# A change to a kernel

A Trainium2 kernel in raw Bass. Each change is traced through the code before it is run; then its result is given, and at the end why.

## The inputs

From the reference program:

~~~python
D_MODEL = 2048
BATCH = 1
SEQ = 256
DEPTH = 1
DEC_BATCH = 8
DEC_SEQ = 1
PAST_LEN = 2048
PAGE_SIZE = 128
D_MIX = D_MODEL
D_CONF = D_MIX // 2
D_LRU = D_MIX - D_CONF
N_CONF_GROUPS = 8
N_LRU_HEADS = 8
LRU_HEAD_DIM = D_LRU // N_LRU_HEADS
CONF_KERNEL = 31
LRU_CONV = 4
LRU_C = 8.0
N_GROUPS = 4
EXPERTS_PER_GROUP = 8
N_EXPERTS = N_GROUPS * EXPERTS_PER_GROUP
TOP_K = 2
D_EXPERT = D_MODEL // 4
D_PLE = 256
EPS = 1e-6
D_IN = 2 * D_CONF + 2 * D_LRU
kernel_name = "hybrid_conformer_rglru_hmoe_step"
~~~

The reference program's inputs, by name, type and shape:

~~~text
x_prompt: float32 [1, 256, 2048]
x_sample: float32 [8, 1, 2048]
state_conf_conv: float32 [1, 8, 30, 1024]
state_lru_conv: float32 [1, 8, 3, 1024]
state_lru_h: float32 [1, 8, 1024]
p_prompt: float32 [1, 1, 256, 256]
p_sample: float32 [1, 8, 1, 256]
norm1_g: float32 [1, 2048]
w_in: float32 [1, 2048, 4096]
b_in: float32 [1, 4096]
conf_dw_w: float32 [1, 31, 1024]
conf_dw_b: float32 [1, 1024]
conf_ln_g: float32 [1, 1024]
conf_ln_b: float32 [1, 1024]
lru_conv_w: float32 [1, 4, 1024]
lru_conv_b: float32 [1, 1024]
lru_wa: float32 [1, 8, 128, 128]
lru_ba: float32 [1, 8, 128]
lru_wx: float32 [1, 8, 128, 128]
lru_bx: float32 [1, 8, 128]
lru_lambda: float32 [1, 1024]
w_out: float32 [1, 2048, 2048]
norm2_g: float32 [1, 2048]
w_grp: float32 [1, 2048, 4]
b_grp: float32 [1, 4]
w_rt: float32 [1, 2048, 32]
b_rt: float32 [1, 32]
w_gate: float32 [1, 32, 2048, 512]
w_up: float32 [1, 32, 2048, 512]
w_down: float32 [1, 32, 512, 2048]
ple_norm_g: float32 [1, 2048]
w_ple: float32 [1, 256, 2048]
w_pg: float32 [1, 2048, 2048]
b_pg: float32 [1, 2048]
final_g: float32 [2048]
~~~

## The kernel

This version passes the check below. Parts that the changes do not touch are left out, as marked.

~~~python
import numpy as np
import concourse.bass as bass
from concourse import mybir
from concourse.alu_op_type import AluOpType as ALU
ACT = mybir.ActivationFunctionType
F32 = mybir.dt.float32
I32 = mybir.dt.int32
U32 = mybir.dt.uint32
AX = mybir.AxisListType.X
D = 2048
SEQ = 256
NB = 8
TOK = SEQ + NB
# ... lines 14 to 16 left out
E = 32
NG = 4
EG = E // NG
F = D // 4
DP = 256
EPS = 1e-6
P = 128
KD = D // P
TC = DC // P
ROWS = [P, P, NB]
NS = 12
CH_IN = 32
CH_OUT = 16
CH_PLE = 2
CH_FRONT = CH_IN + CH_OUT + CH_PLE
CH_EXP = 12
CH_PG0 = CH_FRONT + E * CH_EXP
WIN = 64
# ... lines 35 to 40 stand in the diff
V_N1, V_PN, V_BIN, V_BPG, V_DWB, V_LNG, V_LNB = 248, 264, 280, 312, 328, 336, 344
V_LW, V_LB, V_BA, V_BX, V_LAM, V_H0 = 352, 384, 392, 400, 408, 416
NV = 480
GROUP_COL = [0, 256, 512, 768, 2048, 2560, 3072, 3584]
UW = CK - 1 + TOK
LW = LK - 1 + TOK
CT_IN, CT_OUT, CT_PLE, CT_PG = 0, 32, 48, 64
def build(nc, a, o):
    top = [((nc.sbuf_base + 31) // 32) * 32]
    def region(size):
        at = top[0]
        top[0] += size
        assert top[0] <= nc.sbuf_usable_end, (top[0], nc.sbuf_usable_end)
        return at
    def place(name, shape, dt, at):
        return nc.alloc_sbuf_tensor_at(name, shape, dt, offset=at)
    def sem(name):
# ... lines 58 to 64 stand in the diff
    ring = place("ring", [P, NS, D], F32, r_ring)
    h = place("h", [P, 3, D], F32, r_h)
    U = place("U", [P, TC, UW], F32, r_big)
    at = r_big + TC * UW * 4
    mix = place("mix", [P, KD, TOK], F32, at)
    stage = place("stage", [P, 2, DC], F32, at)
    lstage = place("lstage", [P, DC], F32, at + 8192)
    vrow = place("vrow", [P, 5, P], F32, at + 12288)
    ptmp = place("ptmp", [P, 240], F32, at + 14848)
    at += KD * TOK * 4
    L = place("L", [P, TC, LW], F32, at)
    at += TC * LW * 4
    wr = place("wr", [P, KD, NG + E], F32, at)
    at += KD * (NG + E) * 4
    br = place("br", [P, NG + E], F32, at)
# ... lines 80 to 88 stand in the diff
    xdump = place("xdump", [P, 2, D], F32, r_xs)
    sdump = place("sdump", [P, 512], F32, r_xs + 12288)
    dg = place("dg", [P, 3, P], F32, r_xs + 16896)
    g1 = place("g1", [P, 3, D], F32, r_xs + 16896)
    lxc = place("lxc", [P, TC, TOK], F32, r_xs)
    wa = place("wa", [P, TC, P], F32, r_xs + 8448)
    wx = place("wx", [P, TC, P], F32, r_xs + 8448 + 4096)
    R = place("R", [P, 4, TOK], F32, r_xs + 16640)
    I = place("I", [P, 2, TOK], F32, r_xs + 20864)
    sc_out = place("sc_out", [P, DC], F32, r_xs)
    sl_out = place("sl_out", [P, DC], F32, r_xs + 4096)
    sh_out = place("sh_out", [P, DC], F32, r_xs + 8192)
# ... lines 101 to 115 stand in the diff
    vT = place("vT", [P, NV], F32, at + 1024)
    T = place("T", [P, 4, TOK], F32, at + 2944)
    pconv = place("pconv", [P, TC, NB], F32, at + 2944)
    sqp = place("sqp", [P, 3, 4], F32, r_const + 10560)
    g2n = place("g2n", [P, KD], F32, r_const + 10496)
    zeros = place("zeros", [P, 512], F32, at + 3200)
    sq = place("sq", [P, 2, TOK], F32, at + 7168)
    plru = place("plru", [P, TC, NB], F32, at + 7168)
    sg = place("sg", [P, TOK], F32, at + 9280)
    g2 = place("g2", [P, KD], F32, at + 10336)
    negc = place("negc", [P, TC], F32, at + 10400)
    ssum = place("ssum", [P, 4], F32, at + 10432)
    rstd = place("rstd", [P, 4], F32, at + 10464)
# ... lines 129 to 131 left out
    ra = at + 2944
    rsz = [0]
    def rt(name, shape, dt=F32):
        n = 4
        for s in shape[1:]:
            n *= s
        x = place(name, shape, dt, ra + rsz[0])
        rsz[0] += (n + 31) // 32 * 32
        assert rsz[0] <= 7392
# ... lines 141 to 146 stand in the diff
    gmx = rt("gmx", [P, 3, 8])
    gix = rt("gix", [P, 3, 8], U32)
    gf = rt("gf", [P, 3])
    gex = rt("gex", [P, 3, NG])
    gw = rt("gw", [P, 3])
    oh4 = rt("oh4", [P, 3, NG])
    el = rt("el", [P, 3, NG, EG])
    ein = rt("ein", [P, 3, EG])
# ... lines 155 to 161 left out
    cnt = rt("cnt", [P, E])
# ... lines 163 to 175 left out
    otabi = rt("otabi", [P, 2], I32)
    ps = nc.alloc_psum_tensor("ps", [P, 8, 512], F32)
    y_dram = nc.dram_tensor("y_sorted", (YROWS, D), F32, kind="Internal").ap()
    ov_dram = nc.dram_tensor("over_table", (MAX_OVER, 2), I32, kind="Internal").ap()
# ... lines 180 to 189 left out
    iotas_ready = sem("iotas_ready")
# ... lines 191 to 203 left out
    acc_full = sem("acc_full")
# ... lines 205 to 237 left out
    rx_ready = sem("rx_ready")
    logits_full = sem("logits_full")
    softmax_in = sem("softmax_in")
    softmax_out = sem("softmax_out")
    assigned = sem("assigned")
    ranks_full = sem("ranks_full")
    table_ready = sem("table_ready")
# ... lines 245 to 258 stand in the diff
    over_out = sem("over_out")
    over_free = sem("over_free")
    rows_back = [sem(f"rows_back{c}") for c in range(3)]
    h2_ready = sem("h2_ready")
    pg_ready = sem("pg_ready")
    prod_ready = sem("prod_ready")
    y_ready = sem("y_ready")
# ... lines 266 to 269 left out
    def chunk_view(n):
# ... lines 271 to 281 left out
        if n < CH_FRONT:
            v = a["w_ple"].rearrange("l (k p) c -> p (l k) c", p=P)
            return v[:, n - CH_FRONT + 2:n - CH_FRONT + 3, :], D
# ... lines 285 to 289 left out
    def used(n):
        if n < CH_IN + CH_OUT:
            if n % 4 == 3:
                return acc_full, n + 1
            return chunk_used, 3 * (n // 4) + n % 4 + 1
        if n < CH_FRONT:
            return acc_full, CT_PG
        m = n - CH_PG0
        if m % 4 == 3:
            return acc_full, CT_PG + m + 1
        return chunk_used, 3 * (CH_IN + CH_OUT) // 4 + 6 * E + 3 * (m // 4) + m % 4 + 1
    def used_expert(e, j):
        if j in (6, 7):
            return main["products"], e + 1
        if j == CH_EXP - 1:
            return main["down"], e + 1
# ... lines 306 to 315 left out
    def down_view(e, t):
        return a["w_down"].rearrange("l e (t p) d -> t p (l e) d", p=P)[t, :, bass.ds(e, 1), :]
    def expert_view(e, j):
        if j < 8:
            return (gate_v, up_v)[j % 2][:, bass.ds(e, 1), j // 2 * D:(j // 2 + 1) * D]
        return down_view(e, j - 8)
    @block.sync
    def _(sp):
        def load(n):
# ... lines 325 to 329 left out
            if w == 256:
                dst = ring[:, slot(n), :].rearrange("p (k h c) -> p k h c", c=w, h=2)
                for half in range(2):
                    sp.dma_start(dst[:, :, half, :], src[half]).then_inc(slot_loaded[slot(n)], 16)
# ... lines 334 to 337 left out
        sp.dma_start(h[0:NB, 2, :], a["x_sample"][:, 0, :]).then_inc(x_loaded[2], 16)
        sp.dma_start(h[:, 0, :], a["x_prompt"][0, 0:P, :]).then_inc(x_loaded[0], 16)
        for n, (dst, src) in enumerate(row_loads(a, vrow, stage, lstage, g2)):
# ... lines 341 to 350 left out
        with sp.Fori(1, E) as e:
# ... lines 352 to 356 left out
        n_over = sp.value_load(offs[0:1, 40:41], min_val=0, max_val=MAX_OVER)
        with sp.If(n_over > 0):
            sp.wait_ge(main["down"], E)
            with sp.Fori(0, n_over) as i:
                e = sp.value_load(ov_dram[bass.ds(i, 1), 0:1], min_val=0, max_val=E - 1)
# ... lines 362 to 374 left out
    def _(pool):
        pool.memset(ident[:, :], 0.0).then_inc(consts_ready, 1)
        pool.memset(ones[:, :], 1.0).then_inc(consts_ready, 1)
        pool.memset(U[:, :, 0:CK - 1], 0.0).then_inc(consts_ready, 1)
        pool.memset(L[:, :, 0:LK - 1], 0.0).then_inc(consts_ready, 1)
        pool.memset(zeros[:, :], 0.0).then_inc(zeros_ready, 1)
        pool.wait_ge(consts_ready, 4)
        pool.affine_select(out=ident[:, :], in_=ident[:, :], compare_op=ALU.not_equal, fill=1.0,
                           base=0, pattern=[[-1, P]], channel_multiplier=1).then_inc(consts_ready, 1)
        pool.dma_start(o["conf_sample"][0, :, 0:CK - 2, :], a["state_conf_conv"][0, :, 1:CK - 1, :])\
            .then_inc(state_out, 16)
        pool.dma_start(o["lru_sample"][0, :, 0:LK - 2, :], a["state_lru_conv"][0, :, 1:LK - 1, :])\
# ... lines 387 to 395 stand in the diff
        pool.wait_ge(tail_taken, 2)
        pool.dma_start(o["lru_prompt"][0, 0, :, :], sl_out[0:LK - 1, :]).then_inc(state_out, 16)
        pool.dma_start(o["lru_sample"][0, :, LK - 2, :], sl_out[LK - 1:LK - 1 + NB, :]).then_inc(state_out, 16)
        pool.wait_ge(tail_taken, 3)
        pool.dma_start(o["h_prompt"][0, :, :], sh_out[0:1, :]).then_inc(state_out, 16)
        pool.dma_start(o["h_sample"][0, :, :], sh_out[1:1 + NB, :]).then_inc(state_out, 16)
        pool.memset(tri[:, :], 1.0).then_inc(iotas_ready, 1)
        pool.wait_ge(iotas_ready, 1)
        pool.affine_select(out=tri[:, :], in_=tri[:, :], compare_op=ALU.is_gt, fill=0.0, base=0,
                           pattern=[[1, P]], channel_multiplier=-1).then_inc(iotas_ready, 1)
        pool.iota(i32r[:, :], [[1, E]], base=0, channel_multiplier=0,
                  allow_small_or_imprecise_dtypes=True).then_inc(iotas_ready, 1)
        pool.iota(win64[:, :], [[WIN, 4]], base=WIN, channel_multiplier=0,
                  allow_small_or_imprecise_dtypes=True).then_inc(iotas_ready, 1)
# ... lines 410 to 441 stand in the diff
                pool.indirect_dma_start(g[0:r, c, :], None, y_dram[:, :],
                                        bass.IndirectOffsetOnAxis(ap=rowix[0:r, q, c:c + 1], axis=0))\
                    .then_inc(rows_back[c], 16)
        pool.wait_ge(state_out, 16 * 8)
    @block.tensor
    def _(pe):
        def turn(out, src, r):
            if r == P:
                return pe.transpose(out, src, ident[:, :])
            return pe.matmul(out, src, ident[:, :], start=True, stop=True)
        def dense(n, chunk0, rhs, kt, wait_k=None):
            if CT_OUT <= n - 3 < CT_PLE:
# ... lines 454 to 456 left out
            for k in range(kt):
                if kt == KD:
                    ch, kk = chunk0 + k // 4, k % 4
                    w = ring[:, slot(ch), kk * 512 + (n % 4) * P:kk * 512 + (n % 4) * P + P]
                    first, done = n % 4 == 0 and kk == 0, n % 4 == 3 and kk == 3
                else:
                    ch = chunk0 + k
                    w = ring[:, slot(ch), (n - CT_PLE) * P:(n - CT_PLE + 1) * P]
                    first, done = n == CT_PLE, False
                if first:
# ... lines 467 to 469 left out
                mm = pe.matmul(ps[:, n % 3, 0:TOK], w, rhs[:, k, :], start=(k == 0), stop=(k == kt - 1))
                if done and k < kt - 1:
                    mm.then_inc(chunk_used, 1)
            mm.then_inc(acc_full, 1)
# ... lines 474 to 477 left out
        for b in range(5):
            w = widths[b]
            last = pe.transpose(ps[:, 7, c0:c0 + w], vrow[0:w, b, :], ident[0:w, 0:w])
            c0 += w
        last.then_inc(vec_turned, 1)
        def turn_states(first):
            if first == 0:
                pe.wait_ge(late_rows, 32)
            for j in range(first, first + 4):
# ... lines 487 to 489 left out
                pe.transpose(ps[:, b, 0:120], stage[0:120, 0, j * P:(j + 1) * P], ident[0:120, 0:120])
                pe.transpose(ps[:, b, 120:240], stage[0:120, 1, j * P:(j + 1) * P], ident[0:120, 0:120])\
                    .then_inc(state_turned, 1)
        def turn_lru_states():
            pe.wait_ge(vec_ready, 1)
            for j in range(TC):
                last = pe.transpose(ps[:, 7, j * 24:(j + 1) * 24], lstage[0:24, j * P:(j + 1) * P], ident[0:24, 0:24])
            last.then_inc(state_turned, 1)
        def turn_x(base, src, ready):
            pe.wait_ge(dg_ready, ready)
            for k in range(KD):
                if k >= 4:
                    if k % 2 == 0:
                        pe.wait_ge(xT_dve, base + k // 2 - 1)
                    else:
                        pe.wait_ge(xT_act, base + k // 2 - 1)
# ... lines 506 to 518 left out
        def mean():
            pe.wait_ge(conv_done, TC)
            for j in range(TC):
                mm = pe.matmul(ps[:, 6, 0:TOK], ones[:, :], mix[:, j, :], start=(j == 0), stop=(j == TC - 1))
            mm.then_inc(mean_full, 1)
        def var(p):
            pe.wait_ge(sq_ready, 2 * p + 2)
            for j in range(2 * p, 2 * p + 2):
                mm = pe.matmul(ps[:, 7, 0:TOK], ones[:, :], sq[:, j % 2, :], start=(j == 0), stop=(j == TC - 1))
            mm.then_inc(sq_used, 1)
# ... lines 529 to 560 left out
        def turn_tails(which):
# ... lines 562 to 564 left out
            for j in range(TC):
                src, r = [(U[:, j, SEQ:UW], CK - 1 + NB), (L[:, j, SEQ:LW], LK - 1 + NB), (htail[:, j, :], 1 + NB)][which]
                last = turn(ps[0:r, 5 + j // 4, (j % 4) * P:(j % 4 + 1) * P], src, r)
            last.then_inc(tail_turned, 1)
        def turn_router(m):
# ... lines 570 to 574 left out
            for c in range(3):
                r = ROWS[c]
                last = pe.transpose(ps[:, 6, c * P:c * P + r], h[0:r, c, m * P:(m + 1) * P], ident[0:r, 0:r])
            last.then_inc(r_turned, 1)
        def logits(m):
# ... lines 580 to 582 left out
            for c in range(3):
                r = ROWS[c]
                mm = pe.matmul(ps[0:r, 7, c * 64:c * 64 + NG + E], rxT[:, m % 3, c * P:c * P + r], wr[:, m, :],
                               start=(m == 0 and c == 0), stop=(m == KD - 1), skip_group_check=True)
            if m == KD - 1:
                mm.then_inc(logits_full, 1)
        for n in range(CT_OUT, CT_PLE):
# ... lines 590 to 599 left out
            if m in (8, 9):
# ... lines 601 to 606 left out
                for c in range(3):
                    r = ROWS[c]
                    last = pe.transpose(ps[:, 5, c * P:c * P + r], prow[0:r, c, k * P:(k + 1) * P], ident[0:r, 0:r])
                last.then_inc(p_turned, 1)
        turn_back(KD - 1, 0)
        logits(KD - 3)
        turn_router(KD - 2)
        logits(KD - 2)
# ... lines 615 to 621 stand in the diff
        for c in range(3):
            r = ROWS[c]
            for cc in range(c + 1):
                rr = ROWS[cc]
                pe.matmul(ps[0:r, 6, c * 64:c * 64 + E], ones[0:rr, 0:r] if cc < c else tri[0:r, 0:r],
                          asg[0:rr, cc, :], start=(cc == 0), stop=(cc == c))
        for c in range(3):
# ... lines 629 to 650 stand in the diff
                loaded(2 * j + 1)
                for kk in range(4):
                    k = 4 * j + kk
                    for part in range(2):
                        mm = pe.matmul(ps[part * WIN:(part + 1) * WIN, 0, :], xwin[:, k, :],
                                       ring[:, slots[2 * j + part], kk * F:(kk + 1) * F],
                                       start=(k == 0), stop=(k == KD - 1))
# ... lines 658 to 663 stand in the diff
                               ident[WIN:2 * WIN, WIN:2 * WIN], start=True, stop=True)
            mm.then_inc(sems["turned"], 1)
            pe.wait_ge(sems["hid"], i + 1)
            for t in range(4):
                loaded(8 + t)
                for b in range(2):
                    for half in range(2):
                        q = 2 * half + b
                        mm = pe.matmul(ps[half * WIN:(half + 1) * WIN, 2 + b, :], hid[:, t, :],
# ... lines 673 to 688 stand in the diff
                expert(i, extra, list(range(CH_EXP)), over_wait, False)
        turn_x(8, lambda c, k: h[0:ROWS[c], c, k * P:(k + 1) * P], 6)
        def wait_xT3(k):
            if k % 2 == 0:
                pe.wait_ge(xT_dve, 8 + k // 2 + 1)
            else:
                pe.wait_ge(xT_act, 8 + k // 2 + 1)
        def turn_prod(m):
# ... lines 697 to 703 left out
        for n in range(CT_PG, CT_PG + KD):
            dense(n, CH_PG0 + 4 * ((n - CT_PG) // 4), xT, KD, wait_xT3 if n == CT_PG else None)
            if n > CT_PG:
                turn_prod(n - CT_PG - 1)
        turn_prod(KD - 1)
    @block.scalar
    def _(act):
# ... lines 711 to 714 left out
        def link(ins):
            step(ins)
            act.wait_ge(act_order, order[0])
# ... lines 718 to 734 left out
        link(act.activation(spt[:, 0, :], spt[:, 0, :], ACT.Exp, scale=-1.0))
        step(act.activation(spt[:, 1, :], spt[:, 0, :], ACT.Ln, bias=ones[:, 0:1]))
        def take_xT(base, gain):
            for k in range(1, KD, 2):
                act.wait_ge(x_turned, 2 * base + k + 1)
                act.activation(xT[:, k, :], ps[:, 3 + k % 4, 0:TOK], ACT.Copy, scale=gain(k)).then_inc(xT_act, 1)
# ... lines 741 to 748 left out
        def quarter_squares(q, base, dump):
            act.wait_ge(h_added, base + 4 * q + 4)
# ... lines 751 to 758 left out
            if j >= 2:
                act.wait_ge(i_used, j - 1)
            act.activation(I[:, j % 2, :], ps[:, 4, 0:TOK], ACT.Sigmoid, bias=vT[:, V_BX + j:V_BX + j + 1])\
                .then_inc(gates_taken, 1)
        def decays(b):
            act.wait_ge(gates_taken, 4 * b + 4)
            act.wait_ge(vec_ready, 2)
# ... lines 766 to 772 stand in the diff
                last = act.activation(R[:, j, :], R[:, j, :], ACT.Exp, scale=negc[:, 4 * b + j:4 * b + j + 1])
            last.then_inc(tanh_ready, 1)
            act.wait_ge(z_ready, b + 1)
            act.activation(T[:, :, :], T[:, :, :], ACT.Sqrt, scale=-1.0).then_inc(beta_ready, 1)
        for n in range(CT_OUT):
            g, i = n // 4, n % 4
            col = V_BIN + GROUP_COL[g] // P + (i if g >= 4 else i % 2 + i // 2 * TC)
            bias = vT[:, col:col + 1]
            bank = ps[:, n % 3, 0:TOK]
            act.wait_ge(acc_full, n + 1)
# ... lines 783 to 812 left out
        for j in range(TC):
            act.wait_ge(scaled, j + 1)
            act.activation(mix[:, j, :], mix[:, j, :], ACT.Silu, scale=vT[:, V_LNG + j:V_LNG + j + 1],
                           bias=vT[:, V_LNB + j:V_LNB + j + 1]).then_inc(mixc_ready, 1)
        def take_router(m):
            act.wait_ge(r_turned, m + 1)
            act.activation(rxT[:, m % 3, :], ps[:, 6, 0:TOK], ACT.Copy, scale=g2n[:, m:m + 1]).then_inc(rx_ready, 1)
        for m in range(KD):
            n = CT_OUT + m
            act.wait_ge(acc_full, n + 1)
            if m >= 2:
                act.wait_ge(h_turned, m - 1)
            act.activation(hT[:, m % 2, :], ps[:, n % 3, 0:TOK], ACT.Copy).then_inc(hT_ready, 1)
# ... lines 826 to 829 left out
            if m in (9, 10):
                act.wait_ge(p_turned, m - 8)
                act.activation(pT[:, m - 9, :], ps[:, 5, 0:TOK], ACT.Copy).then_inc(pT_ready, 1)
        take_router(KD - 2)
        take_router(KD - 1)
        quarter_squares(3, 0, sdump)
        act.wait_ge(ms_ready, 2)
        act.activation(ssum[:, 0:3], ssum[:, 0:3], ACT.Sqrt).then_inc(root_ready, 1)
# ... lines 838 to 844 stand in the diff
            act.wait_ge(acc_full, n + 1)
            act.activation(pleT[:, m, :], ps[:, n % 3, 0:TOK], ACT.Copy).then_inc(acc_free, 1)
        for c in range(3):
# ... lines 848 to 875 stand in the diff
            act.wait_ge(h2_ready, n + 1)
            squares(g0[0:r, c, :], h[0:r, c, :], ssum[0:r, c:c + 1])
        act.wait_ge(ms_ready, 3)
        act.activation(ssum[:, 0:3], ssum[:, 0:3], ACT.Sqrt).then_inc(root_ready, 1)
        act.dma_start(fing[:, :], a["final_g"].partition_broadcast(P)).then_inc(fing_loaded, 16)
        take_xT(8, lambda k: vT[:, V_PN + k:V_PN + k + 1])
        for m in range(KD):
            n = CT_PG + m
            act.wait_ge(acc_full, n + 1)
# ... lines 885 to 894 left out
        act.activation(hg[:, 1, :], hg[:, 1, :], ACT.Copy, scale=rstd[:, 1:2]).then_inc(y_act, 1)
# ... lines 896 to 898 left out
    def _(dve):
# ... lines 900 to 904 left out
        def link(ins):
            dve.wait_ge(dve_order, step(ins))
        def stt(out, in0, s, in1, op0, op1):
            return dve.scalar_tensor_tensor(out=out, in0=in0, scalar=s, in1=in1, op0=op0, op1=op1)
        def inverse_rms(n):
            dve.tensor_scalar(ssum[:, 0:3], ssum[:, 0:3], 1.0 / D, EPS, ALU.mult, ALU.add).then_inc(ms_ready, 1)
            dve.wait_ge(root_ready, n)
            return dve.reciprocal(rstd[:, 0:3], ssum[:, 0:3])
        def diagonals():
            for c in range(3):
                r = ROWS[c]
                dve.tensor_scalar(dg[0:r, c, 0:r], ident[0:r, 0:r], rstd[0:r, c:c + 1], None, ALU.mult)\
# ... lines 917 to 929 left out
        def take_xT(base, gain):
            for k in range(0, KD, 2):
                dve.wait_ge(x_turned, 2 * base + k + 1)
# ... lines 933 to 948 left out
        for j in range(TC):
            dve.wait_ge(state_turned, j + 1)
            link(dve.tensor_tensor(ptmp[:, :].rearrange("p (b t) -> p b t", b=NB),
                                   ps[:, 3 + j % 4, 0:240].rearrange("p (b t) -> p b t", b=NB),
                                   cw[:, j:j + 1, :].broadcast_to([P, NB, CK - 1]), ALU.mult))
            dve.tensor_reduce(pconv[:, j, :], ptmp[:, :].rearrange("p (b t) -> p b t", b=NB), AX, ALU.add)\
                .then_inc(state_used, 1)
            dve.wait_ge(state_used, j + 1)
        link(dve.tensor_tensor(pconv[:, :, :], pconv[:, :, :],
                               vT[:, V_DWB:V_DWB + TC].unsqueeze(2).broadcast_to([P, TC, NB]), ALU.add))
        dve.wait_ge(state_turned, TC + 1)
        lw = vT[:, V_LW:V_LW + TC * (LK - 1)].rearrange("p (t c) -> p c t", c=TC)
        for j in range(TC):
            link(dve.tensor_tensor(ptmp[:, 0:24].rearrange("p (b t) -> p b t", b=NB),
                                   ps[:, 7, j * 24:(j + 1) * 24].rearrange("p (b t) -> p b t", b=NB),
                                   lw[:, j:j + 1, :].broadcast_to([P, NB, LK - 1]), ALU.mult))
            link(dve.tensor_reduce(plru[:, j, :], ptmp[:, 0:24].rearrange("p (b t) -> p b t", b=NB), AX, ALU.add))
        link(dve.tensor_tensor(plru[:, :, :], plru[:, :, :],
                               vT[:, V_LB:V_LB + TC].unsqueeze(2).broadcast_to([P, TC, NB]), ALU.add))
        dve.wait_ge(consts_ready, 5)
        for p in range(0, TC, 2):
# ... lines 970 to 986 left out
            for j in (p, p + 1):
                w = vT[:, (CK - 1) * TC + j:(CK - 1) * TC + j + 1]
                stt(mix[:, j, SEQ:TOK], U[:, j, UW - NB:UW], w, pconv[:, j, :], ALU.mult, ALU.add)\
                    .then_inc(conv_done, 1)
        def lconv(j):
# ... lines 992 to 999 left out
            stt(lxc[:, j, SEQ:TOK], L[:, j, LW - NB:LW], w, plru[:, j, :], ALU.mult, ALU.add).then_inc(lconv_done, 1)
        def gated(j):
# ... lines 1002 to 1031 left out
        for j in range(4):
            lconv(4 + j)
            gated(j)
        recur(0)
        gelu_mul(0)
        gated(4)
# ... lines 1038 to 1040 left out
        for j in range(1, 4):
            gelu_mul(j)
            gated(4 + j)
# ... lines 1044 to 1055 left out
        def add_back(m, base):
            dve.wait_ge(h_turned, base + m + 1)
# ... lines 1058 to 1060 left out
            dve.tensor_tensor(h[0:NB, 2, cols], h[0:NB, 2, cols], b[0:NB, 2 * P:3 * P], ALU.add).then_inc(h_added, 1)
        for m in range(KD):
            add_back(m, 0)
            if m in (2, 4, 6):
                w = m // 2 - 1
                dst, r = [(sc_out, CK - 1 + NB), (sl_out, LK - 1 + NB), (sh_out, 1 + NB)][w]
# ... lines 1067 to 1089 left out
        link(dve.tensor_tensor(gex[:, :, :], logit[:, :, 0:NG], gmx[:, :, 0:1].broadcast_to([P, 3, NG]), ALU.subtract))
        dve.wait_ge(iotas_ready, 5)
        link(dve.tensor_tensor(oh4[:, :, :], i32r[:, 0:NG].unsqueeze(1).broadcast_to([P, 3, NG]),
                               gf[:, :].unsqueeze(2).broadcast_to([P, 3, NG]), ALU.is_equal))
        for c in range(3):
            last = dve.tensor_tensor(el[:, c, :, :], logit[:, c, NG:].rearrange("p (g j) -> p g j", g=NG),
                                     oh4[:, c, :].unsqueeze(2).broadcast_to([P, NG, EG]), ALU.mult)
# ... lines 1097 to 1107 left out
        for q in range(2):
            last = stt(ef[:, :, q], gf[:, :], float(EG), ef[:, :, q], ALU.mult, ALU.add)
        link(last)
        for q in range(2):
            last = dve.tensor_tensor(oh[:, q, :, :], i32r[:, :].unsqueeze(1).broadcast_to([P, 3, E]),
                                     ef[:, :, q].unsqueeze(2).broadcast_to([P, 3, E]), ALU.is_equal)
# ... lines 1114 to 1118 left out
        dve.tensor_copy(rank[0:NB, 2, :], rk[0:NB, 2, 0:E])
        link(dve.tensor_copy(cnt[:, :], ps[:, 6, 192:192 + E]))
        link(dve.tensor_tensor_scan(off[:, :], ones[:, 0:E], cnt[:, :], 0.0, ALU.mult, ALU.add))
        link(dve.tensor_tensor(off[:, :], off[:, :], cnt[:, :], ALU.subtract))
        for q in range(2):
            link(dve.tensor_tensor(prod[:, :, :], oh[:, q, :, :], rank[:, :, :], ALU.mult))
            link(dve.tensor_reduce(rnk[:, q, :], prod[:, :, :], AX, ALU.add))
            link(dve.tensor_tensor(prod[:, :, :], oh[:, q, :, :], off[:, :].unsqueeze(1).broadcast_to([P, 3, E]), ALU.mult))
            link(dve.tensor_reduce(pos[:, q, :], prod[:, :, :], AX, ALU.add))
        link(dve.tensor_tensor(pos[:, :, :], pos[:, :, :], rnk[:, :, :], ALU.add))
        dve.wait_ge(iotas_ready, 6)
        for c in range(3):
            r = ROWS[c]
            link(dve.tensor_scalar(onehot[0:r, c, :], iota[0:r, :], pos[0:r, 0, c:c + 1], None, ALU.is_equal))
            stt(onehot[0:r, c, :], iota[0:r, :], pos[0:r, 1, c:c + 1], onehot[0:r, c, :], ALU.is_equal, ALU.add)\
                .then_inc(hot_ready, 1)
        dve.wait_ge(softmax_out, 1)
        link(dve.tensor_reduce(gw[:, :], gex[:, :, :], AX, ALU.add))
        link(dve.tensor_scalar(wts[:, 1, :], ex[:, :], 1.0, None, ALU.add))
        link(dve.tensor_tensor(gw[:, :], gw[:, :], wts[:, 1, :], ALU.mult))
        link(dve.reciprocal(wts[:, 0, :], gw[:, :]))
        link(dve.tensor_tensor(wts[:, 1, :], wts[:, 0, :], ex[:, :], ALU.mult))
        link(dve.tensor_scalar(rnk[:, :, :], rnk[:, :, :], float(WIN), float(XW), ALU.is_ge, ALU.mult))
# ... lines 1142 to 1147 stand in the diff
        ov = over[:, :, :].rearrange("p e c -> p (e c)")
        oi = oidx[:, :, :].rearrange("p e c -> p (e c)")
        link(dve.tensor_tensor_scan(oi, ones[:, :], ov, 0.0, ALU.mult, ALU.add))
        link(dve.tensor_copy(offs[0:1, 40:41], oi[0:1, E * 4 - 1:E * 4]))
        link(dve.tensor_tensor(oi, oi, ov, ALU.subtract))
        link(dve.tensor_scalar(osel[:, :, :], oidx[:, :, :], pidx[:, 0:1], None, ALU.is_equal))
        link(dve.tensor_tensor(osel[:, :, :], osel[:, :, :], over[:, :, :], ALU.mult))
        link(dve.tensor_tensor(opr[:, :, :], osel[:, :, :], i32r[:, :].unsqueeze(2).broadcast_to([P, E, 4]), ALU.mult))
        link(dve.tensor_reduce(otab[:, 0:1], opr[:, :, :].rearrange("p e c -> p (e c)"), AX, ALU.add))
        link(dve.tensor_tensor(opr[:, :, :], off[:, :].unsqueeze(2).broadcast_to([P, E, 4]), wb, ALU.add))
# ... lines 1158 to 1175 stand in the diff
                .then_inc(sems["gated"], 1)
            dve.wait_ge(sems["turned"], i + 1)
            dve.tensor_copy(hid[:, :, :].rearrange("p t w -> p (t w)"), ps[:, 1, 0:4 * WIN]).then_inc(sems["hid"], 1)
# ... lines 1179 to 1201 stand in the diff
            r = ROWS[c]
            dve.wait_ge(rows_back[c], 32)
            link(stt(h[0:r, c, :], g0[0:r, c, :], wts[0:r, 0, c:c + 1], h[0:r, c, :], ALU.mult, ALU.add))
            stt(h[0:r, c, :], g1[0:r, c, :], wts[0:r, 1, c:c + 1], h[0:r, c, :], ALU.mult, ALU.add).then_inc(h2_ready, 1)
        dve.wait_ge(ssq_act, 2 + 12 + 3)
        link(inverse_rms(3))
        diagonals()
        take_xT(8, lambda k: vT[:, V_PN + k:V_PN + k + 1])
        dve.wait_ge(fing_loaded, 16)
        def final_gain(q):
            cols = slice(512 * q, 512 * (q + 1))
            dve.wait_ge(h_added, KD + 4 * q + 4)
            dve.tensor_tensor(hg[:, 0:2, cols], h[:, 0:2, cols], fing[:, cols].unsqueeze(1).broadcast_to([P, 2, 512]),
                              ALU.mult)
            link(dve.tensor_tensor(hg[0:NB, 2, cols], h[0:NB, 2, cols], fing[0:NB, cols], ALU.mult))
        for m in range(KD):
            dve.wait_ge(acc_free, freed(CT_PG + m))
# ... lines 1219 to 1234 left out
def row_loads(a, vrow, stage, lstage, g2):
    def rows(x):
# ... lines 1237 to 1240 left out
    at = 0
    for name, n in (("norm1_g", 16), ("ple_norm_g", 16), ("b_in", 32), ("b_pg", 16), ("conf_dw_b", 8),
                    ("conf_ln_g", 8), ("conf_ln_b", 8)):
        yield vrow[at:at + n, 2, :], rows(a[name])
        at += n
    yield vrow[0:32, 3, :], a["lru_conv_w"].rearrange("l t (c p) -> (l t c) p", p=P)
    yield vrow[32:40, 3, :], rows(a["lru_conv_b"])
    yield vrow[40:48, 3, :], a["lru_ba"].rearrange("l h j -> (l h) j")
    yield vrow[48:56, 3, :], a["lru_bx"].rearrange("l h j -> (l h) j")
    yield vrow[56:64, 3, :], rows(a["lru_lambda"])
    yield vrow[64:128, 3, :], a["state_lru_h"].rearrange("l b (c p) -> (l b c) p", p=P)
    yield vrow[0:16, 4, :], rows(a["norm2_g"])
    yield g2[:, :], a["norm2_g"].rearrange("l (p k) -> p (l k)", k=KD)
# ... lines 1254 to 1259 left out
OUTPUTS = [("y_prompt", (1, SEQ, D)), ("y_sample", (NB, 1, D)), ("conf_prompt", (1, 1, CK - 1, DC)),
           ("conf_sample", (1, NB, CK - 1, DC)), ("lru_prompt", (1, 1, LK - 1, DC)),
           ("lru_sample", (1, NB, LK - 1, DC)), ("h_prompt", (1, 1, DC)), ("h_sample", (1, NB, DC))]
# ... lines 1263 to 1278 left out
~~~

## The check

Each version is built for the chip and then run in the instruction-level simulator with its race detector on. The run must end, and the outputs must be finite and agree with the reference within bounds. A version can fail by a data race, a semaphore race, a deadlock, NaN or inf, wrong values, a read of memory that it has not written, or a refusal by the build. The simulator fills memory that was never written with NaN and refuses most reads of bytes that still belong to an earlier tile.

## Change 1, to the kernel above

~~~diff
--- before.py
+++ after.py
@@ -35,6 +35,9 @@
 NSLOT = 2 * TOK
 XW = NSLOT + WIN
 HALF = NSLOT // 2
+PLE_FIRST = 8
+LOW = WIN // 2
+R_BIG = 37888
 YROWS = -(-2 * XW // (2 * P)) * 2 * P
 MAX_OVER = NSLOT // WIN
 V_CW = 0
@@ -58,7 +61,7 @@
         return nc.alloc_semaphore(name)
     r_ring = region(NS * 8192)
     r_h = region(3 * 8192)
-    r_big = region(KD * XW * 4)
+    r_big = region(R_BIG)
     r_xs = region(3 * 8192)
     r_xt = region(KD * TOK * 4)
     r_const = region(10616)
@@ -80,9 +83,10 @@
     at += 160
     htail = place("htail", [P, TC, NB + 1], F32, at)
     at += 288
-    assert at <= r_big + KD * XW * 4
+    assert at <= r_big + R_BIG
     sdump2 = place("sdump2", [P, 512], F32, r_big + 4 * 8192)
-    xsort = place("xsort", [P, KD, XW], F32, r_big)
+    ysb = place("ysb", [P, 2, D // 2], F32, r_big)
+    xrow = place("xrow", [P, 2, 512], F32, r_big + 8192)
     g0 = place("g0", [P, 3, D], F32, r_big)
     hg = place("hg", [P, 3, D], F32, r_big)
     fing = place("fing", [P, D], F32, r_big + 3 * 8192)
@@ -101,15 +105,15 @@
     pleT = place("pleT", [P, KD, TOK], F32, r_xs)
     xT = place("xT", [P, KD, TOK], F32, r_xt)
     hT = place("hT", [P, 2, TOK], F32, r_xt)
-    onehot = place("onehot", [P, 3, NSLOT], F32, r_xt)
-    iota = place("iota", [P, NSLOT], F32, r_xt + 6336)
+    onehot = place("onehot", [P, 3, XW], F32, r_xt)
+    iota = place("iota", [P, XW], F32, r_xt + 7104)
     rxT = place("rxT", [P, 3, TOK], F32, r_xt + 13632)
     prow = place("prow", [P, 3, DP], F32, r_xt + 8448)
     pT = place("pT", [P, 2, TOK], F32, r_xt + 11520)
-    xwin = place("xwin", [P, KD, WIN], F32, r_xt)
-    ysb = place("ysb", [P, 2, D // 2], F32, r_xt + 4096)
-    hid = place("hid", [P, 4, WIN], F32, r_xt + 12288)
-    sgl = place("sgl", [P, F], F32, r_xt + 13312)
+    xwin = place("xwin", [P, KD, WIN], F32, r_xt + 7104)
+    hid = place("hid", [P, 4, WIN], F32, r_xt + 11200)
+    wslot = place("wslot", [P, 3, WIN], F32, r_xt + 14272)
+    sgl = place("sgl", [P, F], F32, r_xt + 12224)
     at = r_const
     ident = place("ident", [P, P], F32, at)
     ones = place("ones", [P, P], F32, at + 512)
@@ -141,6 +145,8 @@
         return x
     offs = rt("offs", [1, 64], I32)
     wts = rt("wts", [P, 2, 3])
+    high = place("high", [1, 2, 40], I32, r_big + 36864)
+    highf = place("highf", [1, 2, E], F32, r_big + 37184)
     rowix = rt("rowix", [P, 2, 3], I32)
     logit = rt("logit", [P, 3, NG + E])
     gl = rt("gl", [P, 3, 8])
@@ -245,14 +251,11 @@
     table_out = sem("table_out")
     hot_ready = sem("hot_ready")
     onehot_ready = sem("onehot_ready")
-    sort_full = sem("sort_full")
-    sort_dve = sem("sort_dve")
-    sort_act = sem("sort_act")
-    pad_ready = sem("pad_ready")
     p_turned = sem("p_turned")
     pT_ready = sem("pT_ready")
     y_out = sem("y_out")
-    expert_steps = ("window", "products", "silu", "gated", "turned", "hid", "down", "evac")
+    y_high = sem("y_high")
+    expert_steps = ("slots", "gathered", "rows", "rows_turned", "window", "products", "silu", "gated", "turned", "hid", "down", "evac")
     main = {n: sem(f"main_{n}") for n in expert_steps}
     extra = {n: sem(f"extra_{n}") for n in expert_steps}
     over_loaded = sem("over_loaded")
@@ -387,9 +390,9 @@
             .then_inc(state_out, 16)
         pool.wait_ge(acc_full, 8)
         pool.wait_ge(zeros_ready, 1)
-        for x in range(2):
-            pool.dma_start(y_dram[x * YROWS // 2:(x + 1) * YROWS // 2, :].rearrange("(p r) (a b) -> p (r a) b", p=P, b=512),
-                           zeros[:, :].unsqueeze(1).broadcast_to([P, YROWS // P * 2, 512])).then_inc(y_out, 16)
+        for x in range(4):
+            pool.dma_start(y_dram[x * YROWS // 4:(x + 1) * YROWS // 4, :].rearrange("(p r) (a b) -> p (r a) b", p=WIN, b=512),
+                           zeros[0:WIN, :].unsqueeze(1).broadcast_to([WIN, YROWS // WIN, 512])).then_inc(y_out, 16)
         pool.wait_ge(tail_taken, 1)
         pool.dma_start(o["conf_prompt"][0, 0, :, :], sc_out[0:CK - 1, :]).then_inc(state_out, 16)
         pool.dma_start(o["conf_sample"][0, :, CK - 2, :], sc_out[CK - 1:CK - 1 + NB, :]).then_inc(state_out, 16)
@@ -410,32 +413,50 @@
         pool.iota(pidx[:, :], [[0, 1]], base=0, channel_multiplier=1,
                   allow_small_or_imprecise_dtypes=True).then_inc(iotas_ready, 1)
         pool.wait_ge(acc_full, CT_OUT)
-        pool.iota(iota[:, :], [[1, NSLOT]], base=0, channel_multiplier=0,
-                  allow_small_or_imprecise_dtypes=True).then_inc(iotas_ready, 1)
         pool.dma_start(prow[:, 0:2, :], a["p_prompt"][0, 0].rearrange("(c p) d -> p c d", p=P)).then_inc(p_loaded, 16)
         pool.dma_start(prow[0:NB, 2, :], a["p_sample"][0, :, 0, :]).then_inc(p_loaded, 16)
+        pool.wait_ge(p_turned, 2)
+        pool.iota(iota[:, :], [[1, XW]], base=0, channel_multiplier=0,
+                  allow_small_or_imprecise_dtypes=True).then_inc(iotas_ready, 1)
         pool.wait_ge(table_ready, 1)
         pool.dma_start(ov_dram[:, :], otabi[0:MAX_OVER, :]).then_inc(table_out, 16)
-        def rows_of(row):
-            return y_dram[bass.ds(row, WIN), :].rearrange("r (h c) -> h r c", h=2)
+        def store(row, buf, first, n, out_sem):
+            for half in range(2):
+                pool.dma_start(y_dram[bass.ds(row, n), half * D // 2:(half + 1) * D // 2],
+                               ysb[half * WIN + first:half * WIN + first + n, buf, :]).then_inc(out_sem, 16)
+        def take_slots(start, sems):
+            pool.tensor_copy(wslot[:, 0:2, :], onehot[:, 0:2, bass.ds(start, WIN)])
+            pool.tensor_copy(wslot[0:NB, 2, :], onehot[0:NB, 2, bass.ds(start, WIN)]).then_inc(sems["slots"], 1)
+        pool.wait_ge(onehot_ready, 3)
+        pool.wait_ge(acc_full, CT_PG)
+        take_slots(0, main)
         with pool.Fori(0, E, 2) as e2:
             for par in range(2):
+                following = pool.value_load(offs[0:1, bass.ds(e2 + par + 1, 1)], min_val=0, max_val=NSLOT)
+                pool.wait_ge(main["gathered"], e2 + par + 1)
+                take_slots(following, main)
                 start = pool.value_load(offs[0:1, bass.ds(e2 + par, 1)], min_val=0, max_val=NSLOT)
                 pool.wait_ge(main["evac"], 2 * (e2 + par) + 2)
-                pool.wait_ge(y_out, 16 * (e2 + par + 2))
-                pool.dma_start(rows_of(start), ysb[:, par, :]).then_inc(y_out, 16)
+                pool.wait_ge(y_out, 32 * (e2 + par + 2))
+                tokens = pool.value_load(high[0:1, 0, bass.ds(e2 + par, 1)], min_val=0, max_val=NSLOT)
+                with pool.If(tokens > LOW):
+                    stored = pool.value_load(high[0:1, 1, bass.ds(e2 + par, 1)], min_val=32, max_val=32 * E)
+                    store(start + LOW, par, LOW, WIN - LOW, y_high)
+                    pool.wait_ge(y_high, stored)
+                store(start, par, 0, LOW, y_out)
+        pool.wait_ge(main["slots"], E + 1)
         pool.wait_ge(table_out, 16)
         n_over = pool.value_load(offs[0:1, 40:41], min_val=0, max_val=MAX_OVER)
-        pool.wait_ge(y_out, 16 * (E + 2))
+        pool.wait_ge(y_out, 32 * (E + 2))
         with pool.If(n_over > 0):
             pool.sem_inc(over_free, 1)
             with pool.Fori(0, n_over) as i:
                 start = pool.value_load(ov_dram[bass.ds(i, 1), 1:2], min_val=0, max_val=NSLOT)
+                take_slots(start, extra)
                 pool.wait_ge(extra["evac"], 2 * i + 2)
-                pool.dma_start(rows_of(start + XW), ysb[:, 0, :]).then_inc(over_out, 16)
-                pool.wait_ge(over_out, 16 * (i + 1))
+                store(start + XW, 0, 0, WIN, over_out)
+                pool.wait_ge(over_out, 32 * (i + 1))
                 pool.sem_inc(over_free, 1)
-        pool.wait_ge(main["window"], E + 1)
         for c in (2, 0, 1):
             r = ROWS[c]
             for q, g in ((0, g0), (1, g1)):
@@ -615,7 +636,7 @@
         turn_router(KD - 1)
         logits(KD - 1)
         pe.wait_ge(pT_ready, 2)
-        for n in range(CT_PLE, CT_PLE + 12):
+        for n in range(CT_PLE, CT_PLE + PLE_FIRST):
             dense(n, CH_IN + CH_OUT, pT, 2)
         pe.wait_ge(assigned, 1)
         pe.wait_ge(iotas_ready, 5)
@@ -629,22 +650,28 @@
             mm = pe.matmul(ps[:, 6, 192:192 + E], ones[0:ROWS[c], :], asg[0:ROWS[c], c, :],
                            start=(c == 0), stop=(c == 2))
         mm.then_inc(ranks_full, 1)
-        for n in range(CT_PLE + 12, CT_PG):
+        for n in range(CT_PLE + PLE_FIRST, CT_PG):
             dense(n, CH_IN + CH_OUT, pT, 2)
-        pe.wait_ge(onehot_ready, 3)
-        m = 0
-        for half in range(2):
-            for k in range(KD):
-                if m >= 2:
-                    pe.wait_ge(sort_dve if m % 2 == 0 else sort_act, m // 2)
+        def gather(i, sems):
+            pe.wait_ge(sems["slots"], i + 1)
+            for b in range(2):
                 for c in range(3):
                     r = ROWS[c]
-                    mm = pe.matmul(ps[:, 4 + m % 2, 0:HALF], h[0:r, c, k:D:KD],
-                                   onehot[0:r, c, half * HALF:(half + 1) * HALF], start=(c == 0), stop=(c == 2))
-                mm.then_inc(sort_full, 1)
-                m += 1
+                    for half in range(2):
+                        q = 2 * half + b
+                        mm = pe.matmul(ps[half * WIN:(half + 1) * WIN, 4 + b, :].rearrange("w (k p) -> w k p", k=4),
+                                       wslot[0:r, c, :],
+                                       h[0:r, c, :].rearrange("t (p k) -> t k p", k=KD)[:, 4 * q:4 * q + 4, :],
+                                       start=(c == 0), stop=(c == 2))
+            mm.then_inc(sems["gathered"], 1)
+        def turn_rows(i, sems):
+            pe.wait_ge(sems["rows"], 2 * i + 2)
+            for b in range(2):
+                for kk in range(4):
+                    last = pe.transpose(ps[:, 6 + b, kk * P:(kk + 1) * P], xrow[:, b, kk * P:(kk + 1) * P], ident[:, :])
+            last.then_inc(sems["rows_turned"], 1)
         pe.wait_ge(acc_free, freed(CT_PG - 1))
-        def expert(i, sems, slots, loaded, release_chunks):
+        def expert(i, sems, slots, loaded, release_chunks, following=False):
             pe.wait_ge(sems["window"], i + 1)
             for j in range(4):
                 loaded(2 * j)
@@ -658,6 +685,8 @@
                 if j < 3 and release_chunks:
                     mm.then_inc(chunk_used, 1)
             mm.then_inc(sems["products"], 1)
+            if following:
+                gather(i + 1, sems)
             pe.wait_ge(sems["gated"], i + 1)
             for t in range(4):
                 mm = pe.matmul(ps[:, 1, t * WIN:(t + 1) * WIN], sgl[WIN:2 * WIN, t * P:(t + 1) * P],
@@ -673,16 +702,25 @@
                                        ring[:, slots[8 + t], q * 512:(q + 1) * 512], start=(t == 0), stop=(t == 3))
                 if t < 3 and release_chunks:
                     mm.then_inc(chunk_used, 1)
+                if t == 1 and following:
+                    turn_rows(i + 1, sems)
             mm.then_inc(sems["down"], 1)
         main_slots = [slot(CH_FRONT + j) for j in range(CH_EXP)]
-        with pe.Fori(0, E) as e:
+        def main_expert(e, following):
             def main_loaded(j):
                 pe.wait_ge(slot_loaded[main_slots[j]], e * 16 + slot_count(CH_FRONT + j))
-            expert(e, main, main_slots, main_loaded, True)
+            expert(e, main, main_slots, main_loaded, True, following)
+        gather(0, main)
+        turn_rows(0, main)
+        with pe.Fori(0, E - 1) as e:
+            main_expert(e, True)
+        main_expert(E - 1, False)
         pe.wait_ge(table_out, 16)
         n_over = pe.value_load(offs[0:1, 40:41], min_val=0, max_val=MAX_OVER)
         with pe.If(n_over > 0):
             with pe.Fori(0, n_over) as i:
+                gather(i, extra)
+                turn_rows(i, extra)
                 def over_wait(j):
                     if j == 0:
                         pe.wait_ge(over_loaded, 16 * CH_EXP * (i + 1))
@@ -766,7 +804,7 @@
             if b:
                 act.wait_ge(scan_done, 1)
             else:
-                act.wait_ge(y_out, 32)
+                act.wait_ge(y_out, 64)
             for j in range(4):
                 act.activation(T[:, j, :], R[:, j, :], ACT.Tanh, scale=negc[:, 4 * b + j:4 * b + j + 1])
             for j in range(4):
@@ -838,7 +876,7 @@
         act.wait_ge(state_out, 16 * 8)
         for m in range(KD):
             n = CT_PLE + m
-            if m == 12:
+            if m == PLE_FIRST:
                 act.wait_ge(softmax_in, 1)
                 act.activation(gex[:, :, :], gex[:, :, :], ACT.Exp)
                 act.activation(ex[:, :], ex[:, :], ACT.Exp).then_inc(softmax_out, 1)
@@ -848,28 +886,31 @@
             r = ROWS[c]
             act.wait_ge(hot_ready, c + 1)
             act.activation(onehot[0:r, c, :], onehot[0:r, c, :], ACT.Copy, scale=rstd[0:r, c:c + 1]).then_inc(onehot_ready, 1)
-        act.wait_ge(pad_ready, 1)
-        for m in range(1, 2 * KD, 2):
-            half, k = m // KD, m % KD
-            act.wait_ge(sort_full, m + 1)
-            act.activation(xsort[:, k, half * HALF:(half + 1) * HALF], ps[:, 5, 0:HALF], ACT.Copy,
-                           scale=g2[:, k:k + 1]).then_inc(sort_act, 1)
-        def expert(i, par, sems):
+        def take_rows(i, sems):
+            act.wait_ge(sems["gathered"], i + 1)
+            act.activation(xrow[:, 0, :], ps[:, 4, :], ACT.Copy).then_inc(sems["rows"], 1)
+        def expert(i, par, sems, following=False):
             act.wait_ge(sems["products"], i + 1)
             act.activation(sgl[WIN:2 * WIN, :], ps[0:WIN, 0, :], ACT.Silu).then_inc(sems["silu"], 1)
+            if following:
+                take_rows(i + 1, sems)
             act.wait_ge(sems["down"], i + 1)
             if sems is main:
-                act.wait_ge(y_out, (i + 1) * 16)
+                act.wait_ge(y_out, (i + 1) * 32)
             act.activation(ysb[:, par, 0:512], ps[:, 2, :], ACT.Copy).then_inc(sems["evac"], 1)
         act.wait_ge(table_ready, 1)
-        with act.Fori(0, E, 2) as e2:
+        take_rows(0, main)
+        with act.Fori(0, E - 2, 2) as e2:
             for par in range(2):
-                expert(e2 + par, par, main)
+                expert(e2 + par, par, main, True)
+        expert(E - 2, 0, main, True)
+        expert(E - 1, 1, main)
         act.wait_ge(table_out, 16)
         n_over = act.value_load(offs[0:1, 40:41], min_val=0, max_val=MAX_OVER)
         with act.If(n_over > 0):
             with act.Fori(0, n_over) as i:
                 act.wait_ge(over_free, i + 1)
+                take_rows(i, extra)
                 expert(i, 0, extra)
         for n, c in enumerate((2, 0, 1)):
             r = ROWS[c]
@@ -1142,6 +1183,11 @@
         link(dve.tensor_tensor(rowix[:, :, :], pos[:, :, :], rnk[:, :, :], ALU.add))
         link(dve.tensor_copy(offs[0:1, 0:E], off[0:1, :]))
         link(dve.memset(offs[0:1, E:E + 1], NSLOT))
+        link(dve.tensor_scalar(highf[:, 0, :], cnt[0:1, :], float(LOW), None, ALU.is_gt))
+        link(dve.tensor_tensor_scan(highf[:, 1, :], ones[0:1, 0:E], highf[:, 0, :], 0.0, ALU.mult, ALU.add))
+        link(dve.tensor_scalar(highf[:, 1, :], highf[:, 1, :], 32.0, None, ALU.mult))
+        dve.tensor_copy(high[:, 1, 0:E], highf[:, 1, :])
+        link(dve.tensor_copy(high[:, 0, 0:E], cnt[0:1, :]))
         cb = cnt[:, :].unsqueeze(2).broadcast_to([P, E, 4])
         wb = win64[:, :].unsqueeze(1).broadcast_to([P, E, 4])
         link(dve.tensor_tensor(over[:, :, :], cb, wb, ALU.is_gt))
@@ -1158,18 +1204,16 @@
         link(dve.tensor_tensor(opr[:, :, :], opr[:, :, :], osel[:, :, :], ALU.mult))
         link(dve.tensor_reduce(otab[:, 1:2], opr[:, :, :].rearrange("p e c -> p (e c)"), AX, ALU.add))
         dve.tensor_copy(otabi[:, :], otab[:, :]).then_inc(table_ready, 1)
-        dve.memset(xsort[:, :, NSLOT:XW], 0.0).then_inc(pad_ready, 1)
-        for m in range(0, 2 * KD, 2):
-            half, k = m // KD, m % KD
-            dve.wait_ge(sort_full, m + 1)
-            dve.tensor_scalar(xsort[:, k, half * HALF:(half + 1) * HALF], ps[:, 4, 0:HALF], g2[:, k:k + 1], None,
-                              ALU.mult).then_inc(sort_dve, 1)
-        dve.wait_ge(sort_dve, KD)
-        dve.wait_ge(sort_act, KD)
-        dve.wait_ge(table_ready, 1)
         dve.wait_ge(acc_full, CT_PG)
-        def take_window(start, window):
-            dve.tensor_copy(xwin[:, :, :], xsort[:, :, bass.ds(start, WIN)]).then_inc(window, 1)
+        def take_rows(i, sems):
+            dve.wait_ge(sems["gathered"], i + 1)
+            dve.tensor_copy(xrow[:, 1, :], ps[:, 5, :]).then_inc(sems["rows"], 1)
+        def take_window(i, sems):
+            dve.wait_ge(sems["rows_turned"], i + 1)
+            dve.tensor_tensor(xwin[:, :, :].rearrange("p (h x) w -> p x h w", h=2),
+                              ps[:, 6:8, :].rearrange("p b (k h w) -> p (b k) h w", h=2, w=WIN),
+                              g2[:, :].rearrange("p (h x) -> p x h", h=2).unsqueeze(3).broadcast_to([P, 8, 2, WIN]),
+                              ALU.mult).then_inc(sems["window"], 1)
         def expert(i, sems):
             dve.wait_ge(sems["silu"], i + 1)
             dve.tensor_tensor(sgl[WIN:2 * WIN, :], sgl[WIN:2 * WIN, :], ps[WIN:2 * WIN, 0, :], ALU.mult)\
@@ -1179,23 +1223,28 @@
         def take_results(i, par, sems):
             dve.wait_ge(sems["down"], i + 1)
             if sems is main:
-                dve.wait_ge(y_out, (i + 1) * 16)
+                dve.wait_ge(y_out, (i + 1) * 32)
             dve.tensor_copy(ysb[:, par, 512:1024], ps[:, 3, :]).then_inc(sems["evac"], 1)
-        take_window(0, main["window"])
-        with dve.Fori(0, E, 2) as e2:
+        take_rows(0, main)
+        take_window(0, main)
+        with dve.Fori(0, E - 2, 2) as e2:
             for par in range(2):
                 expert(e2 + par, main)
-                start = dve.value_load(offs[0:1, bass.ds(e2 + par + 1, 1)], min_val=0, max_val=NSLOT)
-                take_window(start, main["window"])
+                take_rows(e2 + par + 1, main)
+                take_window(e2 + par + 1, main)
                 take_results(e2 + par, par, main)
+        expert(E - 2, main)
+        take_rows(E - 1, main)
+        take_window(E - 1, main)
+        take_results(E - 2, 0, main)
+        expert(E - 1, main)
+        take_results(E - 1, 1, main)
         dve.wait_ge(table_out, 16)
         n_over = dve.value_load(offs[0:1, 40:41], min_val=0, max_val=MAX_OVER)
         with dve.If(n_over > 0):
-            dve.wait_ge(main["window"], E + 1)
-            dve.wait_ge(main["down"], E)
             with dve.Fori(0, n_over) as i:
-                start = dve.value_load(ov_dram[bass.ds(i, 1), 1:2], min_val=0, max_val=NSLOT)
-                take_window(start, extra["window"])
+                take_rows(i, extra)
+                take_window(i, extra)
                 expert(i, extra)
                 take_results(i, 0, extra)
         for c in (2, 0, 1):
~~~

### Trace

1. The hunks, in order.
 - Constants PLE_FIRST=8, LOW=32, R_BIG=37888. `xsort` goes. `ysb` and `xrow` enter r_big.
 - r_xt is re-laid: `onehot`, `iota` (now XW wide), `xwin`, `hid`, `wslot`, `sgl`.
 - `high` and `highf` are placed at r_big+36864 and +37184.
 - Sort and pad semaphores go; `y_high` and four step names per dict enter.
 - Pool: four zero DMAs, `iota` moved after `p_turned`, `store`, `take_slots`, conditional high store, final wait changed.
 - PE: rank matmuls after 8 PLE tiles, `gather` (banks 4, 5), `turn_rows` (banks 6, 7), peeled last expert.
 - ACT and DVE: `take_rows`, new `take_window`, peeled loops, `y_out` counts in 32s, `high` computed.

2. Sizes. NSLOT=528, XW=592, and 16·592·4=37888, so r_big is unchanged. r_xt holds 16896 bytes: onehot 0–7104, iota 7104–9472, xwin 7104–11200, hid 11200–12224, sgl 12224–14272, wslot 14272–15040. It fits. In r_big, ysb is 0–8192 and xrow 8192–12288. U (9408) + mix (16896) + L (8544) puts wr at 34848–37152, br from 37152, htail 37312–37600, under the assert. rt space does not grow.

3. Does `high` (36864–37184) or `highf` (37184–37440) clobber live data? It covers the end of wr and parts of br and htail. DVE writes it after copying `cnt` from bank 6, hence after `ranks_full`, which PE raises after `logits(KD - 1)` and after the tail transposes. Skill page "TensorE" says matmuls complete in program order, so wr and htail are finished. br feeds the logits, which precede `assigned`. Closed.

4. Does `iota` overwrite prow (8448–11520)? Bytes 8448–9472 are shared. `pool.wait_ge(p_turned, 2)` now precedes the iota, and the prow DMAs are issued before that wait, so PE can reach both transposes. iota is still the sixth increment of `iotas_ready`. xwin later overwrites iota: DVE writes xwin only after `rows_turned`, which descends from `hot_ready`. Closed.

5. Zero DMAs. YROWS=1280; each takes 320 rows, p=64, r=5, a=4, giving [64, 20, 512], and YROWS//WIN=20. Four give y_out=64, and ACT waits for 64 before T covers `zeros`. Consistent.

6. y_out counts. Pool at expert e waits 32(e+2): e=0 is 64, e=1 is 96, e=31 is 1056; at the end 32·34=1088. Each low store adds two DMAs, 32. ACT and DVE before writing ysb for expert i need store i−2 complete: 64+32(i−1)=32(i+1), as written. Could a later store fill an earlier count? Stores are issued one at a time behind the wait, so no.

7. y_high. `highf[:,1]` is the inclusive count of experts with cnt>32, times 32. Inside the If it is at least 32, so `min_val=32` holds, and each high store adds exactly 32. The wait sits directly after, so the high rows land before expert e+1 can overwrite rows from its own start. With cnt≤32 every wanted row is in the low half; with more than 64, rows of rank ≥64 come from start+XW. Largest overflow row is 528+592+63=1183<1280. Closed.

8. Slots handshake. `take_slots(0)` gives slots=1; iteration e waits gathered e+1, then gives e+2. PE gather(i) waits i+1. At e=31 the start is offs[32]=528, reading 528–591 of a 592-wide onehot. wslot is rewritten only after the gather that read it. The last count is 33 and Pool waits E+1=33.

9. Does the single increment after two Pool copies cover both? The first copy uses all partitions; the second only eight. Skill page "GPSIMD Engine Reference" says completion needs all eight cores, idle ones sending a dummy request, and each core takes its instructions in order. The second's completion therefore follows every core's share of the first. There is no cross-core read between the two. This closes, though less firmly than a counted pair.

10. Gather arithmetic. lhsT is wslot [r, 64], rhs h as [r, 4, 128] with k=4q..4q+3 and p stepping 16; output is 64 partitions × 512 fp32, exactly one bank. Do the interleaved halves clear each other's accumulation? Half 0 is partitions 0–63, half 1 is 64–127. Skill page "PSUM" gives zero regions per bank and 32-partition quadrant, so they are separate. c=2 has K=8 with output start 64, a column position the TensorE page allows. All 128 partitions of banks 4 and 5 are written, so xrow has no unwritten bytes.

11. Transpose and window. Partition half·64+w, bank b, block kk becomes partition p, bank 6+b, column kk·128+half·64+w. `take_window` maps x=4b+kk, h=half to xwin row 8h+x; k=4(2·half+b)+kk equals that. g2 uses the same (h x) split, matching h column p·16+k. One PSUM tensor and one SBUF tensor input is legal for VectorE; the pattern has three free dims, which fits an s3s3d3 layout read as dims beyond the partition.

12. Bank reuse. gather(i+1) rewrites banks 4, 5 after turn_rows(i) waited rows=2i+2, so both readers finished. turn_rows(i+1) rewrites 6, 7 inside expert i, whose first line waits window i+1. Bank 2/3 reuse: gated(i+1) follows silu(i+1), which follows ACT's evac(i), and DVE's own evac(i) precedes it. For expert 0, banks 6 and 7 were read by DVE before `hot_ready`, which leads to slots. xrow is rewritten after the gather that follows its transposes. xwin is rewritten after products(i) in PE order.

13. Deadlock trip, i=0: products(0); gather(1) needs slots 2, which needs gathered 1, already met; ACT silu then rows; DVE gated, hid, rows; PE turns at t=1; DVE window; down; evac. Middle, i=15: slots 17 needs Pool through evac(14) and stores 13 and 14, none depending on expert 15. Last: expert(31) has no following; loops peel 0–29, then 30 on par 0 and 31 on par 1. With PLE_FIRST=8, ACT pauses at m=8 for softmax_in, and PE pauses after eight tiles for `assigned`; DVE's route there needs only logits. No cycle.

14. Overflow trip. Pool issues extra slots after main; ACT waits `over_free` before rows, so PE and hence DVE's evac follow the release of ysb. The removed DVE waits are replaced by rows_turned through PE order.

15. Final gather. g0 covers ysb and xrow; g1 (r_xs+16896, 24576 long) covers all of r_xt. Pool has waited evac 64, y_out 1088 and slots 33; PE's last reads of xrow, xwin, wslot, hid and sgl precede that evac. Removing `main["window"]` leaves nothing uncovered.

16. Nothing found reaches a failure. The riskiest new access is the g1 write over wslot and onehot, closed by `pool.wait_ge(main["slots"], E + 1)` together with the last evac wait. Residual doubt lies in builder checks on the K=8 matmuls at partition 64 and the four-dim DVE operand, and in the Pool pair of step 9. The forecast is a pass.

Verdict before the run: it passes the check (chance of passing: 75 in 100).

### Result

The version passed the check.

## Why change 1 passed

A near version failed with a semaphore race:

~~~text
SemaphoreRace: Activation (I-3078) waits for semaphore $183 y_out >= 32, which can be met by Pool (I-510) (incremented it to 16), Pool (I-511) (incremented it to 32) and also by Pool (I-512) (incremented it to 48), Pool (I-513) (incremented it to 64): on hardware the wait may pass after either.
~~~

From that version to this one:

~~~diff
--- before.py
+++ after.py
@@ -805,5 +805,5 @@
                 act.wait_ge(scan_done, 1)
             else:
-                act.wait_ge(y_out, 32)
+                act.wait_ge(y_out, 64)
             for j in range(4):
                 act.activation(T[:, j, :], R[:, j, :], ACT.Tanh, scale=negc[:, 4 * b + j:4 * b + j + 1])
~~~

The near version broke at the end of the zero fill. `for x in range(4):` now issues four DMAs that read `zeros`, each adding 16, so `y_out` reaches 64 only when all four are done. `T` starts at `at + 2944` and is 4·264·4 = 4224 bytes long, so it covers `zeros` at `at + 3200` (2048 bytes). ACT's first write of `T` for `b` = 0 must therefore follow the whole fill.

`act.wait_ge(y_out, 64)` keeps that order. The near version differs only in this line, with 32. Its message says the wait for 32 can be met by I-510 and I-511, and also by I-512 and I-513. Two of the fills, or a mix of parts, may count as enough while another still reads `zeros`.

In the kernel before the change, `for x in range(2):` gave 2·16 = 32, so 32 then meant all fills.

The deciding rule comes from the message and from the Trainium skill's DMA page: DMAs in flight on one semaphore may fill each other's counts, so only the full total shows that all landed. The later waits fit the new unit: 64 + 32(i−1) = 32(i+1). What a chip does with this version was not run.

The trace in hindsight. The forecast was right. Step 5 decided it: four fills, total 64, and ACT waiting for 64 before `T` covers `zeros`; step 6 carried the unit of 32 per expert to 1056 and 1088. Step 13's "DVE's route there needs only logits" is too narrow: DVE also waits at `dve.wait_ge(iotas_ready, 5)` before it forms `oh`. No cycle comes of it: Pool issues the fifth increment before `pool.wait_ge(acc_full, CT_OUT)`, behind its waits up to `tail_taken` 3, and DVE raises `tail_taken` to 3 ahead of `dve.wait_ge(iotas_ready, 5)`. Step 3's place of the tail transposes, step 12's claim that DVE read banks 6 and 7 before `hot_ready`, and the rest of DVE's route in step 13 rest partly on left-out lines. The pass settles for the build and simulator the doubts of step 16: the K=8 matmuls at partition 64, the DVE operand and the Pool pair of step 9. It does not settle them for a chip.

To carry over. When a transfer is split into more DMAs on one semaphore, recount every wait on that semaphore, in particular the wait that guards reuse of the source buffer, so that it asks for the full new total.
